# A change to a kernel

A Trainium2 kernel in raw Bass. Each change is traced through the code before it is run; then its result is given, and at the end why.

## The inputs

From the reference program:

~~~python
D_MODEL = 1024
BATCH = 1
SEQ = 256
DEPTH = 1
CTX_LEN = 256
GRID_W = 64
MIX_W = D_MODEL
F_W = MIX_W // 2
F_GROUPS = 4
F_GROUP_W = F_W // F_GROUPS
DN_W = MIX_W - F_W
DN_HEADS = 4
DK = DN_W // DN_HEADS
DV = DN_W // DN_HEADS
QK_W = DN_HEADS * DK
V_W = DN_HEADS * DV
CONV_CH = 2 * QK_W + V_W
W_IN = F_W + CONV_CH + V_W + 4 * DN_HEADS
CONV_K = 3
CHUNK = 64
N_GROUPS = 4
EXPERTS_PER_GROUP = 8
N_EXPERTS = N_GROUPS * EXPERTS_PER_GROUP
TOP_K = 2
D_EXPERT = D_MODEL // 2
MOE_BLOCK = 128
EPS = 1e-6
DEPTH_2 = 2
N_MEM = 256
ROPE_THETA = 500000.0
Q_BLOCK = 128
MLA_HEADS = 8
MLA_NOPE = 64
MLA_ROPE = 32
MLA_V = 64
MLA_Q_LORA = 384
MLA_KV_LORA = 256
SGU_GROUPS = 4
SGU_GROUP_DIM = 64
SGU_WIDTH = SGU_GROUPS * SGU_GROUP_DIM
SGU_CHUNK = 128
DIFF_HEADS = 4
DIFF_QK_DIM = 32
DIFF_V_DIM = 2 * DIFF_QK_DIM
DIFF_ROT = (2 * DIFF_QK_DIM) // 4 // 2
MIX_WIDTH = MLA_HEADS * MLA_V + SGU_WIDTH + DIFF_HEADS * DIFF_V_DIM
P_CQ = MLA_Q_LORA
P_CKV = MLA_KV_LORA
P_KR = MLA_ROPE
def setup_inputs(seed=0):
    out = dict(first_inputs(seed))
    for name, value in second_inputs(seed + 1).items():
        if name != "x":
            out[name + "_2"] = value
    return out
def setup_inputs(seed=0):
    import zlib
    import numpy as np
    out = dict(_drawn_inputs(seed))
    spreads = {}
    factors = {'c_ctx': 3.241,
     'b_mod': 3.002,
     'norm1_g': 4.751,
     'onorm_g': 5.153,
     'norm2_g': 4.104,
     'b_group': 34.559,
     'b_router': 6.402,
     'mla_cq_g_2': 8.0,
     'mla_ckv_g_2': 4.325,
     'diff_lam_k1_2': 3.22,
     'diff_lam_k2_2': 3.563,
     'ffn_conv_b_2': 5.746,
     'sgu_norm_g_2': 3.955,
     'sgu_b_s_2': 4.087,
     'diff_sub_g_2': 3.681}
    for name, (base, spread) in spreads.items():
        noise = np.random.default_rng([zlib.crc32(name.encode()), seed]).standard_normal(out[name].shape)
        drawn = base * np.exp(spread * noise) if base else spread * noise
        out[name] = jnp.asarray(drawn.astype(out[name].dtype))
    for name, factor in factors.items():
        out[name] = (out[name] * factor).astype(out[name].dtype)
    return out
~~~

## The kernel

This version passes the check below. Parts that the changes do not touch are left out, as marked.

~~~python
from contextlib import ExitStack
import concourse.bass as bass
from concourse import mybir
F32 = mybir.dt.float32
I32 = mybir.dt.int32
ALU = mybir.AluOpType
ACT = mybir.ActivationFunctionType
AX = mybir.AxisListType
P = 128
D = 1024
T = 256
TT = T // P
# ... lines 13 to 17 left out
GRID_R, GRID_W = 4, 64
# ... lines 19 to 23 left out
MLA_H, MLA_D, MLA_R = 8, 96, 32
DIFF_H = 4
XH = 4
N_FREQ = 24
# ... lines 28 to 30 left out
FFN_PAIRS = DFF // 256
# ... lines 32 to 84 left out
def trunk_kernel(nc, stream, par_d, row_d, cst_d, dft_d, xc_d, mem_d, pos_d, sguw_d, out_d):
    ctx = ExitStack()
    with ctx:
# ... lines 88 to 99 left out
        arena = sb("arena", [P, 19456])
# ... lines 101 to 114 left out
        def PR(name, *dims):
            o, n = PAR[name]
            return view(par, o, *(dims or (n,)))
        def RW(name, *dims):
            o, n = ROW[name]
            return view(row, o, *(dims or (n,)))
        ident, ones = C("ident"), C("ones")
# ... lines 122 to 130 left out
        def bank(b, *dims):
            n = 1
            for d in dims:
                n *= d
            k = -(-n // 512)
            v = ps[:, b:b + k, :].rearrange("p a b -> p (a b)")[:, 0:n]
            if len(dims) == 2:
                v = v.rearrange("p (a b) -> p a b", a=dims[0])
            elif len(dims) == 3:
                v = v.rearrange("p (a b c) -> p a b c", a=dims[0], b=dims[1])
            return v
        def over(a, shape, axis=1):
            return a.unsqueeze(axis).to_broadcast(shape)
        def wA(s, c, half, kc=KC):
            n = SLOT // kc
            return ring[:, s % SLOTS, c * n + half * P:c * n + half * P + P]
        def wB(s, c, lo, n, kc=KC, width=None):
# ... lines 148 to 162 left out
        ang, angk, cosx, sinx = S(TT, N_FREQ), S(TT, N_FREQ), S(TT, N_FREQ), S(TT, N_FREQ)
# ... lines 164 to 170 left out
        mx, nmx, rsum, rinv = S(2, 4), S(2, 4), S(2, 4), S(2, 4)
        lam_p, lam_s, nlam = S(2, 32), S(4), S(2)
        st8, st8b = S(8), S(8)
        def A(at, *dims):
            return view(arena, at, *dims)
# ... lines 176 to 211 left out
        cat = A(6656, KC, T)
        yb = A(8704, KC, T)
        cv = A(8704, 5, T)
        krt = A(9984, TT, 32)
        zt = A(10048, TT, 512)
        dt_ = A(11072, TT, 768)
        qt = A(12608, TT, 768)
        kc = A(14144, TT, 768)
        vt = A(15680, TT, 512)
        QT, KT = A(0, MLA_H, T), A(2048, MLA_H, T)
        rtmp = A(16704, 4, TT * 8 * 16)
        rtk = A(17728, 4, TT * 16)
        Pb = [A(16704, TT, T), A(17216, TT, T), A(13120, TT, T), A(13632, TT, T)]
# ... lines 225 to 232 stand in the diff
        km = A(6656, KC, T)
        cat2, yb2 = A(8704, KC, T), A(6656, KC, T)
        ca = A(8704, 2, 4, T)
        fT = A(10752, 2, 2, T)
        ld_par, ld_cst, ld_x, ld_mem, ld_dft, ld_sgu, out_done = [
            sem(n) for n in ("ld_par", "ld_cst", "ld_x", "ld_mem", "ld_dft", "ld_sgu", "out_done")]
        full = [sem(f"slot_full{i}") for i in range(SLOTS)]
        free = sem("slots_free")
        v_step, a_step, zeroed = sem("v_step"), sem("a_step"), sem("zeroed")
        sq_ok, ss_ps, h_ok, x_ok = sem("sq_ok"), sem("ss_ps"), sem("h_ok"), sem("x_ok")
        root_ok = sem("root_ok")
        silu_0, silu_c_ok, mod_ps, mods_ok = sem("silu_0"), sem("silu_c_ok"), sem("mod_ps"), sem("mods_ok")
        modrow_ok, modt_ps = sem("modrow_ok"), sem("modt_ps")
        proj_ps, proj_ev = sem("proj_ps"), sem("proj_ev")
# ... lines 247 to 250 left out
        gdn = {n: sem("gdn_" + n) for n in ("rows", "neg", "cm", "dd", "dn", "gb", "kk", "pre", "exp", "eq", "m", "ct", "u", "uc", "vv", "d",
                                            "tr", "tok", "nw", "nwc", "vn", "vnc", "st", "S")}
# ... lines 253 to 265 left out
        qk_ok, tq_ps, tq_ev = sem("qk_ok"), sem("tq_ps"), sem("tq_ev")
        sc_ps, max_ok, exp_ok, p_ok, pt_ps, pt_ev, o2_ps, o2_ev = [
            sem("at_" + n) for n in ("sc", "max", "exp", "p", "pt", "ptev", "o", "oev")]
        ln_ok, mix_ps, ob_ok = sem("ln_ok"), sem("mix_ps"), sem("ob_ok")
        ot_ok, tc_ps, cat_ok = sem("ot_ok"), sem("tc_ps"), sem("cat_ok")
# ... lines 271 to 314 left out
        def _(pool):
            pool.wait_ge(h_ok, 1)
            nc.gpsimd.memset(arena[:, 6144:12960], 0.0).then_inc(zeroed, 1)
            def tt(out, a, b, op=ALU.mult):
                return nc.gpsimd.tensor_tensor(out, a, b, op)
            pool.wait_ge(gdn_start, 1)
            for s in range(4):
# ... lines 322 to 330 left out
                for d in range(2):
                    if s:
                        pool.wait_ge(gdn["st"], 2 * s - 1 + d)
# ... lines 334 to 337 left out
                for v in range(1, len(LEVELS)):
                    for d in range(2):
# ... lines 340 to 343 left out
                        tt(bC[:, d], bM[:, d], over(C(f"lev{d}", 7, P)[:, v, :], full_h)).then_inc(gdn["cm"], 1)
        def new_step(eng, step):
            n = [0]
            def link(ins):
                n[0] += 1
                ins.then_inc(step, 1)
                eng.wait_ge(step, n[0])
            return link
        def new_signal(eng):
            counts = {}
            def signal(ins, s, wait=True):
                counts[s.name] = counts.get(s.name, 0) + 1
                ins.then_inc(s, 1)
                if wait:
                    eng.wait_ge(s, counts[s.name])
                return counts[s.name]
            return signal
        @block.tensor
        def _(pe):
# ... lines 363 to 365 left out
            jobs = [0]
            def mm(out, lhsT, rhs, start=True, stop=True, inc=None, tr=False, skip=False):
                if tr:
                    i = nc.tensor.transpose(out, lhsT, rhs)
                else:
                    i = nc.tensor.matmul(out, lhsT, rhs, start=start, stop=stop, skip_group_check=skip)
                if inc is not None:
                    i.then_inc(inc, 1)
                elif pend[0]:
                    i.then_inc(free2 if late[0] else free, pend[0])
                    pend[0] = 0
                return i
# ... lines 378 to 387 left out
            def job_bank():
                j = jobs[0]
                if j >= 4:
                    pe.wait_ge(proj_ev, j - 3)
# ... lines 392 to 420 left out
            with pe.Fori(0, S_MOD // SLOTS) as r:
                for k in range(SLOTS // 4):
# ... lines 423 to 432 left out
                    nc.tensor.transpose(bank(5, T)[:, 0:P], modrow[:, k, 0:P], ident).then_inc(free, 1)
# ... lines 434 to 467 left out
            pe.wait_ge(proj_ev, jobs[0])
# ... lines 469 to 478 left out
            for s in range(4):
# ... lines 480 to 498 left out
                for d in range(2):
                    pe.wait_ge(gdn["ct"], 2 * s + d + 1)
                    for hd in range(H1):
                        mm(bank(d, H1, P)[:, hd, :], bC[:, d, hd, :], ident, tr=True,
                           inc=gdn["u"] if hd == H1 - 1 else None)
# ... lines 504 to 517 left out
                for d in range(2):
                    for hd in range(H1):
                        mm(bank(d, H1, P)[:, hd, :], kT[:, hd, tiles[d] * P:tiles[d] * P + P], ident, tr=True)
                    for hd in range(H1):
                        mm(bank(6 + d, H1, P)[:, hd, :], vT[:, hd, tiles[d] * P:tiles[d] * P + P], ident, tr=True,
                           inc=gdn["tr"] if hd == H1 - 1 else None)
# ... lines 524 to 527 left out
                for d in range(2):
                    pe.wait_ge(gdn["nwc"], 2 * s + d + 1)
                    pe.wait_ge(gdn["S"], 2 * s + d + 1)
                    for hd in range(H1):
                        mm(bank(4 + d, H1, P)[:, hd, :], bT[:, d, hd, :], bD[:, d, hd, :], True, False)
                        mm(bank(4 + d, H1, P)[:, hd, :], bU[:, d, hd, :], bS[:, d, hd, :], False, True,
                           inc=gdn["vn"] if hd == H1 - 1 else None)
# ... lines 535 to 542 left out
            for k in range(2):
                mm(bank(2 + k, 512), ones, sqo[:, 2 * k:2 * k + 2, :].rearrange("p h t -> p (h t)"),
                   inc=o_ps if k else None)
# ... lines 546 to 565 left out
            pe.wait_ge(proj_ev, jobs[0])
            for t in range(TT):
                for c in range(KC):
                    mm(bank(2 * t, KC, P)[:, c, :], h2[:, c, t * P:t * P + P], ident, tr=True,
                       inc=tok_ps if c == KC - 1 else None)
# ... lines 571 to 582 left out
            with pe.Fori(0, rounds) as r:
                with pe.Fori(0, PAIRS) as i:
# ... lines 585 to 591 left out
                    for c in range(KC):
                        for t in range(TT):
                            mm(bank(0, KC, P)[:, c, :], h2tok[:, t, c * P:c * P + P],
                               sel[:, t].rearrange("p e n -> p (e n)"), t == 0, t == 1,
                               inc=g_ps if c % 4 == 3 and t else None)
                    pe.wait_ge(hG_ok, at(2, 3))
                    for j in range(4):
                        n = [arrive_moe(2 * j + e) for e in range(2)]
                        for c in range(KC):
                            if j == 0 and c == 4:
                                pe.wait_ge(hG_ok, at(2, 4))
                            for e in range(2):
                                last = c == KC - 1
# ... lines 605 to 613 left out
                    for k in range(4):
                        mm(bank(0, 4, P)[:, k, :], hid[:, k * P:k * P + P], ident, tr=True,
                           inc=tr_ps if k == 3 else None)
# ... lines 617 to 635 left out
            mm(bank(0, 1), ident, ident[:, 0:1], inc=moe_ps)
            sum_squares([(sq, range(KC))], T)
            for l in range(LAYERS):
# ... lines 639 to 650 left out
                    release()
                sum_squares([(sq, range(3)), (sq, range(3, 5))], T)
                pe.wait_ge(h_ok, norms[0])
                for k in range(2):
                    s = arrive()
                    for t in range(TT):
                        job_b(s, cv, t * P, 0, 384, kc=3, width=384)
                    release()
                s = arrive()
                for t in range(TT):
# ... lines 661 to 709 stand in the diff
                    for kt in range(TT):
# ... lines 711 to 746 stand in the diff
                    for c in range(2):
                        for t in range(TT):
                            mm(bank(6 + k, 2, T)[:, c, t * P:t * P + P], src[:, t, c * P:c * P + P], ident, tr=True,
                               inc=tc_ps if c and t else None)
                pe.wait_ge(cat_ok, 2 * l + 2)
                for k in range(4):
                    s = arrive()
                    for half in range(2):
                        job_a(s, half, cat, T)
# ... lines 756 to 777 left out
                pe.wait_ge(proj_ev, jobs[0])
                attention(range(12, 16))
                pe.wait_ge(o2_ev, 16 * l + 16)
# ... lines 781 to 788 left out
                def up(i):
# ... lines 790 to 792 left out
                    for w in range(2):
                        s = arrive()
                        for half in range(2):
                            for c in range(KC):
                                last = c == KC - 1
# ... lines 798 to 800 left out
                def down(i):
# ... lines 802 to 804 left out
                    for o in range(KC):
                        for k in range(2):
                            mm(bank(4 + o // 2, 2, T)[:, o % 2, :],
                               ring[:, s % SLOTS, k * 1024 + o * P:k * 1024 + o * P + P], fT[:, f % 2, k, :],
                               i == 0 and k == 0 and o % 2 == 0, False, skip=True,
                               inc=ffn_ps if i == FFN_PAIRS - 1 and k and o == KC - 1 else None)
# ... lines 811 to 819 left out
        def _(act):
# ... lines 821 to 824 left out
            signal = new_signal(act)
            jobs, norms = [0], [0]
            def take():
                act.wait_ge(proj_ps, jobs[0] + 1)
                jobs[0] += 1
                return (jobs[0] - 1) % 4
            def evac(dst, src, fn=ACT.Copy, done=True):
                i = A_(dst, src, fn)
                if done:
                    i.then_inc(proj_ev, 1)
            def squares(dst, src, after=None):
# ... lines 836 to 838 left out
                A_(dst, src, ACT.Square).then_inc(sq_ok, 1)
# ... lines 840 to 847 left out
            def root(dst, src, n):
                return A_(dst, src, ACT.Sqrt, scale=1.0 / n, bias=EPS)
            def norm_root(dst=rs[:, 0:T]):
                act.wait_ge(ss_ps, norms[0])
                root(dst, bank(4, T), D).then_inc(root_ok, 1)
            act.wait_ge(ld_par, 16)
            act.wait_ge(silu_0, 1)
            A_(silu_c[:, :, 0:2], PR("c", KC, 2), ACT.Silu).then_inc(silu_c_ok, 1)
# ... lines 856 to 860 left out
            root(rsA, bank(4, 2 * T), D).then_inc(root_ok, 1)
            act.wait_ge(rope_v, 1)
            A_(sinx, angk, ACT.Sin)
            A_(cosx, ang, ACT.Sin).then_inc(rope_a, 1)
            act.wait_ge(rope_v, 2)
            A_(lam_s, lam_s, ACT.Exp)
            A_(nega, RW("alog"), ACT.Exp).then_inc(rope_a, 1)
            with act.Fori(0, S_MOD // SLOTS) as r:
                for k in range(SLOTS // 4):
                    act.wait_ge(mod_ps, r * 3 + k + 1)
                    A_(modrow[:, k, :], bank(k, T), ACT.Copy).then_inc(modrow_ok, 1)
            b = take()
            evac(graw.rearrange("p t k -> p (t k)"), bank(b, 64))
            act.wait_ge(proj_ev, 1)
# ... lines 875 to 888 left out
            for j in range(16):
                b = take()
                if j < 12:
                    grid = padx[:, j, :].rearrange("p (r c) -> p r c", c=PW)[:, 1:1 + GRID_R, 1:1 + GRID_W]
                    src = bank(b, T) if j < 4 else bank(b, 2 * T)
                    if j >= 4:
                        evac(padc[:, j - 4, 1:1 + T], src[:, 0:T], done=False)
                        src = src[:, T:2 * T]
# ... lines 897 to 905 left out
                if j == 12:
                    act.wait_ge(l2_ps, 1)
                    root(rsk.rearrange("p h t -> p (h t)"), bank(4, 8 * T), 1).then_inc(root_ok, 1)
                if j == 14:
                    act.wait_ge(l2_ps, 2)
                    root(rsq.rearrange("p h t -> p (h t)"), bank(4, 4 * T), 1).then_inc(root_ok, 1)
            act.wait_ge(proj_ps, jobs[0])
            act.dma_start(dftT, dft_d).then_inc(ld_dft, 16)
            for g in range(4):
                act.wait_ge(four_ps, 2 * g + 1)
                A_(dftG[:, g % 2, :], bank(g % 2, 2 * T), ACT.Copy).then_inc(four_g, 1)
                act.wait_ge(four_ps, 2 * g + 2)
                A_(catF[:, g, :], bank(2 + g % 2, T), ACT.Copy).then_inc(four_cat, 1)
# ... lines 919 to 921 left out
            A_(et, et, ACT.Exp).then_inc(gate_a, 1)
            for s in range(4):
                for d in range(2):
                    act.wait_ge(gdn["pre"], 2 * s + d + 1)
                    A_(bC[:, d], bC[:, d], ACT.Exp).then_inc(gdn["exp"], 1)
                    if s >= 2:
                        A_(bQ[:, d], bank(d, H1, P), ACT.Exp).then_inc(gdn["eq"], 1)
                for v in range(1, len(LEVELS)):
                    for d in range(2):
                        act.wait_ge(gdn["u"], 14 * s + 2 * v + d + 1)
                        A_(bU[:, d], bank(d, H1, P), ACT.Copy).then_inc(gdn["uc"], 1)
                for d in range(2):
                    act.wait_ge(gdn["nw"], 2 * s + d + 1)
                    A_(bU[:, d], bank(2 + d, H1, P), ACT.Copy, scale=-1.0).then_inc(gdn["nwc"], 1)
                for d in range(2):
                    act.wait_ge(gdn["vn"], 2 * s + d + 1)
                    A_(bV[:, d], bank(4 + d, H1, P), ACT.Copy).then_inc(gdn["vnc"], 1)
# ... lines 939 to 941 left out
            root(rso.rearrange("p h t -> p (h t)"), bank(2, 4 * T), P).then_inc(root_ok, 1)
# ... lines 943 to 952 left out
            root(rs[:, T:2 * T], bank(5, T), D).then_inc(root_ok, 1)
# ... lines 954 to 956 left out
            A_(r4a, r4a, ACT.Exp)
            A_(r1v[:, 2], r1v[:, 2], ACT.Exp).then_inc(rt_a, 1)
            for t in range(TT):
                act.wait_ge(tok_ps, t + 1)
                A_(h2tok[:, t, :], bank(2 * t, D), ACT.Copy).then_inc(hG_ok, 1)
            act.wait_ge(rounds_ok, 1)
            rounds = act.value_load(rounds_i[0:1, 0:1], min_val=1, max_val=T // SLOTN)
            with act.Fori(0, rounds) as r:
                with act.Fori(0, PAIRS) as i:
                    def at(k, c):
                        return r * (PAIRS * k) + i * k + c
                    for k in range(2):
                        act.wait_ge(g_ps, at(2, 1 + k))
                        A_(hG[:, 4 * k:4 * k + 4, :], bank(k, 4, P), ACT.Copy).then_inc(hG_ok, 1)
                    act.wait_ge(gu_ps, at(1, 1))
                    A_(sg, bank(2, 512), ACT.Silu).then_inc(sg_ok, 1)
                    act.wait_ge(tr_ps, at(1, 1))
                    A_(hidT, bank(0, 4, P), ACT.Copy).then_inc(hidT_ok, 1)
                    act.wait_ge(y_ps, at(2, 1))
                    A_(ytok[:, 0:4, :], bank(2, 4, P), ACT.Copy).then_inc(ylow_ok, 1)
            act.wait_ge(x_ok, 2)
            squares(sq, xT[:, :, :])
            norm_root()
            for l in range(LAYERS):
                n0 = 3 + 7 * l
# ... lines 982 to 987 stand in the diff
                b = take()
                evac(krt, bank(b, TT, 32))
                act.wait_ge(proj_ev, jobs[0] - 1)
                squares(sq[:, 0:5, :], cv)
                for k in range(5):
                    b = take()
                    if k < 2:
                        evac(zt[:, :, k * T:k * T + T], bank(b, TT, T), ACT.Gelu_apprx_tanh)
                    else:
                        evac(dt_[:, :, (k - 2) * T:(k - 1) * T], bank(b, TT, T))
# ... lines 998 to 1004 stand in the diff
                        b = take()
                        evac(qt[:, t, k * 384:k * 384 + 384], bank(b, 384))
                for t in range(TT):
                    for n in range(2):
                        b = take()
                        src = bank(b, 4, P)
                        evac(kc[:, t, n * 384:n * 384 + 384].rearrange("p (h d) -> p h d", h=4)[:, :, 0:64],
                             src[:, :, 0:64], done=False)
# ... lines 1013 to 1044 stand in the diff
                    exps(units[0])
# ... lines 1046 to 1055 stand in the diff
                evac_squares(yb)
                def evac_km(chunks):
                    for j in chunks:
                        b = take()
                        evac(km[:, j, :], bank(b, T))
                evac_km(range(4))
                norm_root()
                evac_km(range(4, 6))
                squares(sq, xT[:, :, :], n0 + 3)
                evac_km(range(6, 8))
# ... lines 1066 to 1069 left out
                for j in range(8):
                    b = take()
                    evac(qm[:, j, :], bank(b, T))
# ... lines 1073 to 1089 left out
                A_(yb, bank(4, KC, T), ACT.Copy).then_inc(y_ok, 1)
# ... lines 1091 to 1097 left out
        def _(dve):
            V = nc.vector
            link = new_step(dve, v_step)
            signal = new_signal(dve)
            MUL, ADD, SUB, MAX = ALU.mult, ALU.add, ALU.subtract, ALU.max
            def tt(out, a, b, op=MUL):
                return V.tensor_tensor(out, a, b, op)
            def ts(out, a, s1, op0, s2=None, op1=None):
                return V.tensor_scalar(out, a, s1, s2, op0, op1) if op1 is not None else V.tensor_scalar(out, a, s1, None, op0)
# ... lines 1107 to 1109 left out
            def rstd(v):
                roots[0] += 1
                dve.wait_ge(root_ok, roots[0])
                link(V.reciprocal(v, v))
            V.memset(silu_c, 0.0).then_inc(silu_0, 1)
# ... lines 1115 to 1144 left out
            with dve.Fori(0, S_MOD // SLOTS) as r:
                for k in range(SLOTS // 4):
                    at = r * (2 * SLOTS) + 8 * k
                    dve.wait_ge(modt_ps, r * 3 + k + 1)
                    tt(mods[:, bass.ds(at, 8), :].rearrange("p (q h) v -> p h q v", h=2),
                       bank(5, 2, 4, 32)[:, :, :, 0:2],
                       PR("bmod")[:, bass.ds(at, 8)].rearrange("p (q h) -> p h q", h=2).unsqueeze(3)
                       .to_broadcast([P, 2, 4, 2]), ADD).then_inc(mods_ok, 1)
# ... lines 1153 to 1160 left out
            dve.wait_ge(proj_ev, 1)
# ... lines 1162 to 1170 left out
            for j in range(12):
                dve.wait_ge(proj_ev, 5 + j + 1)
                g = padx[:, j, :].rearrange("p (r c) -> p r c", c=PW)
                dst = qT[:, j, :] if j < 4 else (kT[:, j - 4, :] if j < 8 else vT[:, j - 8, :])
                dx = (dst if j < 4 else dst[:, T:2 * T]).rearrange("p (r c) -> p r c", c=GRID_W)
                taps = [4, 0, 1, 2, 3, 5, 6, 7, 8]
                for n, k in enumerate(taps):
                    src = g[:, k // 3:k // 3 + GRID_R, k % 3:k % 3 + GRID_W]
                    w = cw[:, k, j:j + 1]
                    ins = [ts(dx, src, w, MUL) if n == 0 else stt(dx, src, w, dx)]
                    if j >= 4 and n < 3:
                        k1 = [4, 3, 5][n]
                        src = padc[:, j - 4, k1 - 3:k1 - 3 + T]
# ... lines 1184 to 1201 left out
            for s in range(4):
# ... lines 1203 to 1207 left out
                for d in range(2):
                    dve.wait_ge(gdn["gb"], 2 * s + d + 1)
                    dve.wait_ge(gdn["neg"], 2 * s + d + 1)
                    tt(bC[:, d], bank(d, H1, P), bC[:, d], ADD).then_inc(gdn["pre"], 1)
# ... lines 1212 to 1233 left out
                for d in range(2):
                    dve.wait_ge(gdn["tr"], 2 * s + d + 1)
# ... lines 1236 to 1238 left out
                for d in range(2):
                    dve.wait_ge(gdn["st"], 2 * s + d + 1)
# ... lines 1241 to 1252 left out
            for c in range(KC):
                dve.wait_ge(proj_ev, 21 + c + 1)
# ... lines 1255 to 1274 left out
            dve.wait_ge(proj_ev, 30)
# ... lines 1276 to 1324 left out
            with dve.Fori(0, rounds) as r:
                with dve.Fori(0, PAIRS) as i:
# ... lines 1327 to 1337 left out
                    V.tensor_copy(selT, bank(1, T)).then_inc(selT_ok, 1)
                    dve.wait_ge(y_ps, at(2, 2))
                    V.tensor_copy(ytok[:, 4:8, :], bank(3, 4, P)).then_inc(yhigh_ok, 1)
                ts(rank, rank, -float(SLOTN), ADD).then_inc(rank_dn, 1)
# ... lines 1342 to 1345 left out
            signal(i, x_ok)
            pre_norm(xT, PR("final"))
            for l in range(LAYERS):
                n0 = 3 + 7 * l
                g0 = 16 * l
                e0 = 30 + 55 * l
                pre_norm(h, PR(f"mix_pre{l}"))
                rstd(rs)
                for c in range(5):
                    g = PR(f"cq{l}")[:, c:c + 1] if c < 3 else PR(f"ckv{l}")[:, c - 3:c - 2]
                    i = stt(cv[:, c, :], cv[:, c, :], g, rs[:, 0:T] if c < 3 else rs[:, T:2 * T], MUL, MUL)
                signal(i, h_ok)
                dve.wait_ge(proj_ev, e0 + 8)
# ... lines 1359 to 1365 stand in the diff
                link(tt(tmp, vv, vv))
# ... lines 1367 to 1373 stand in the diff
                    tt(t[2], x2, c)
                    link(tt(t[3], x1, s))
                    put = put or (lambda v: v)
                    tt(o1, put(t[0]), put(t[1]), SUB)
# ... lines 1378 to 1383 stand in the diff
                t8 = [rtmp[:, k].rearrange("p (t h d) -> p t h d", t=TT, h=8) for k in range(4)]
                i = rotate(qv[:, :, :, 64:80], qv[:, :, :, 80:96], table(cosx, 0, 16, 8), table(sinx, 0, 16, 8),
                           qv[:, :, :, 64:80], qv[:, :, :, 80:96], t8)
                signal(i, qk_ok)
                dve.wait_ge(proj_ev, e0 + 19)
                tk = [rtk[:, k].rearrange("p (t d) -> p t d", t=TT) for k in range(4)]
                i = rotate(krt[:, :, 0:16], krt[:, :, 16:32], cosx[:, :, 0:16], sinx[:, :, 0:16],
# ... lines 1391 to 1412 stand in the diff
                            i = ts(Pb[q][:, t, :], Pb[q][:, t, :], rinv[:, q, t:t + 1], MUL)
                    else:
                        link(ts(rinv[:, q, 2:4], rinv[:, q, 2:4], nlam[:, l:l + 1], MUL))
                        for t in range(TT):
                            i = ts(Pb[2 + q][:, t, :], Pb[2 + q][:, t, :], rinv[:, q, 2 + t:3 + t], MUL)
                        link(i)
# ... lines 1419 to 1447 stand in the diff
                i.then_inc(memn_ok, 1)
                post_norm(PR(f"mix_post{l}"))
                pre_norm(h, PR(f"mem_pre{l}"))
                attention(range(12, 16))
                post_norm(PR(f"mem_post{l}"), yb2)
                pre_norm(h, PR(f"ffn_pre{l}"))
                fw = PR(f"fconv{l}", 3, 44)
                for i_ in range(FFN_PAIRS):
                    f = FFN_PAIRS * l + i_
                    q = f % 2
                    dve.wait_ge(tap_ok, f + 1)
                    for side in range(2):
                        for k in range(4):
                            ch = 2 * i_ + k % 2 + 22 * (k // 2)
                            src = bank(2 * q + k // 2, 2, T)[:, k % 2, :]
                            dst = ca[:, q, k, 1:T] if side == 0 else ca[:, q, k, 0:T - 1]
                            src = src[:, 0:T - 1] if side == 0 else src[:, 1:T]
                            i = stt(dst, src, fw[:, 2 * side, ch:ch + 1], dst)
                        if side == 0:
                            link(i)
                    signal(i, conv2_ok, False)
# ... lines 1469 to 1568 left out
~~~

## The check

Each version is built for the chip and then run in the instruction-level simulator with its race detector on. The run must end, and the outputs must be finite and agree with the reference within bounds. A version can fail by a data race, a semaphore race, a deadlock, NaN or inf, wrong values, a read of memory that it has not written, or a refusal by the build. The simulator fills memory that was never written with NaN and refuses most reads of bytes that still belong to an earlier tile.

## Change 1, to the kernel above

~~~diff
--- before.py
+++ after.py
@@ -225,8 +225,8 @@
         PTb = [A(17728, TT, T), A(18240, TT, T)]
         ot = A(18752, TT, 256)
         dqT, dkT = A(8704, 2, T), A(9216, 2, T)
-        ob = A(12608, TT, 256)
-        sguw = A(14144, 4, P)
+        ob = A(8192, TT, 256)
+        sguw = A(3584, 4, P)
         memn = A(14656, KC, T)
         vm = A(10752, TT, D)
         qm = A(12800, KC, T)
@@ -661,49 +661,63 @@
                     for n in range(2):
                         job_b(s, cv[:, 3:5, :], t * P, n * 512, 512, kc=2, width=1024)
                 release()
+                pe.wait_ge(ld_sgu, 16 * (l + 1))
+                pe.wait_ge(ln_ok, 3 * l + 2)
+                for t in range(TT):
+                    for g in range(4):
+                        mm(bank(4, TT * 4, 64)[:, 4 * t + g, :], sguw[:, g, :], zt[:, t, 256 + 64 * g:256 + 64 * g + 64],
+                           inc=mix_ps if t and g == 3 else None)
                 tq0 = 10 * l
-                for k in range(10):
-                    if k >= 4:
-                        pe.wait_ge(tq_ev, tq0 + k - 3)
-                    if k == 0:
-                        pe.wait_ge(qk_ok, 3 * l + 1)
-                    if k == 4:
-                        pe.wait_ge(qk_ok, 3 * l + 2)
-                    if k == 8:
-                        pe.wait_ge(qk_ok, 3 * l + 3)
-                    if k < 8:
-                        src = qt if k < 4 else kc
+                def turn(k):
+                    if k >= 3:
+                        pe.wait_ge(tq_ev, tq0 + k - 2)
+                    b = 5 + k % 3
+                    if k < 2:
+                        for c in range(2):
+                            for t in range(TT):
+                                mm(bank(b, 2, T)[:, c, t * P:t * P + P],
+                                   dt_[:, t, k * 256 + c * P:k * 256 + c * P + P], ident, tr=True,
+                                   inc=tq_ps if c and t else None)
+                    else:
+                        src = qt if k < 6 else kc
                         for hh in range(2):
-                            hd = 2 * (k % 4) + hh
+                            hd = 2 * ((k - 2) % 4) + hh
                             for t in range(TT):
-                                mm(bank(4 + k % 4, 2, T)[0:MLA_D, hh, t * P:t * P + P],
+                                mm(bank(b, 2, T)[0:MLA_D, hh, t * P:t * P + P],
                                    src[:, t, hd * MLA_D:hd * MLA_D + MLA_D], ident, tr=True,
                                    inc=tq_ps if hh and t else None)
-                    else:
+                pe.wait_ge(qk_ok, 3 * l + 1)
+                for k in range(2):
+                    turn(k)
+                pe.wait_ge(qk_ok, 3 * l + 2)
+                for k in range(2, 6):
+                    turn(k)
+                pe.wait_ge(qk_ok, 3 * l + 3)
+                for k in range(6, 10):
+                    turn(k)
+                pe.wait_ge(proj_ev, jobs[0])
+                def scores(u):
+                    g = 16 * l + u
+                    if u < 4:
+                        if u >= 2:
+                            pe.wait_ge(exp_ok, g - 1)
                         for c in range(2):
                             for t in range(TT):
-                                mm(bank(4 + k % 4, 2, T)[:, c, t * P:t * P + P],
-                                   dt_[:, t, (k - 8) * 256 + c * P:(k - 8) * 256 + c * P + P], ident, tr=True,
-                                   inc=tq_ps if c and t else None)
-                pe.wait_ge(tq_ev, tq0 + 10)
-                def scores(g, q, u):
-                    if g >= 2:
-                        pe.wait_ge(exp_ok, g - 1)
-                    for c in range(2 if 8 <= u < 12 else 1):
+                                r = 64 * (u % 2) + 32 * c
+                                mm(bank(2 * (u % 2) + c, TT, T)[:, t, :], dqT[r:r + 32, u // 2, t * P:t * P + P],
+                                   dkT[r:r + 32, u // 2, :], inc=sc_ps if c and t else None)
+                    elif u < 12:
+                        pe.wait_ge(exp_ok, 16 * l + (3 if u < 6 else 4 if u < 8 else u - 3))
                         for t in range(TT):
-                            o = bank(2 * q + c, TT, T)[:, t, :]
-                            last = t == 1 and (c == 1 or not 8 <= u < 12)
-                            if u < 8:
-                                mm(o, QT[0:MLA_D, u, t * P:t * P + P], KT[0:MLA_D, u, :], inc=sc_ps if last else None)
-                            elif u < 12:
-                                r = 64 * (u % 2) + 32 * c
-                                mm(o, dqT[r:r + 32, (u - 8) // 2, t * P:t * P + P], dkT[r:r + 32, (u - 8) // 2, :],
-                                   inc=sc_ps if last else None)
-                            else:
-                                for dc in range(2):
-                                    mm(o, qm[:, 2 * (u - 12) + dc, t * P:t * P + P], km[:, 2 * (u - 12) + dc, :],
-                                       dc == 0, dc == 1, inc=sc_ps if last and dc else None)
-                def values(g, q, u):
+                            mm(bank(u % 4, TT, T)[:, t, :], QT[0:MLA_D, u - 4, t * P:t * P + P], KT[0:MLA_D, u - 4, :],
+                               inc=sc_ps if t else None)
+                    else:
+                        for t in range(TT):
+                            for dc in range(2):
+                                mm(bank(u % 4, TT, T)[:, t, :], qm[:, 2 * (u - 12) + dc, t * P:t * P + P],
+                                   km[:, 2 * (u - 12) + dc, :], dc == 0, dc == 1, inc=sc_ps if t and dc else None)
+                def turn_p(u):
+                    g, q = 16 * l + u, u % 2
                     pe.wait_ge(p_ok, g + 1)
                     if g >= 2:
                         pe.wait_ge(pt_ev, g - 1)
@@ -711,36 +725,39 @@
                         for t in range(TT):
                             mm(bank(4 + q, TT, T)[:, kt, t * P:t * P + P], Pb[q][:, t, kt * P:kt * P + P], ident,
                                tr=True, inc=pt_ps if kt and t else None)
+                def values(u):
+                    g, q = 16 * l + u, u % 2
                     pe.wait_ge(pt_ev, g + 1)
                     if g >= 2:
                         pe.wait_ge(o2_ev, g - 1)
-                    for k in range(1 if u < 8 else 2):
+                    for k in range(1 if 4 <= u < 12 else 2):
                         for kt in range(TT):
-                            if u < 8:
+                            if u < 4:
+                                mm(bank(6 + q, TT, 64)[:, k, :], PTb[q][:, kt, k * P:k * P + P],
+                                   dt_[:, kt, 512 + u * 64:512 + u * 64 + 64],
+                                   kt == 0, kt == 1, inc=o2_ps if kt and k else None)
+                            elif u < 12:
                                 r = 64 * (u % 2)
-                                mm(bank(6 + q, T)[r:r + 64, :], vt[:, kt, u * 64:u * 64 + 64], PTb[q][:, kt, :],
-                                   kt == 0, kt == 1, inc=o2_ps if kt else None)
-                            elif u < 12:
-                                mm(bank(6 + q, TT, 64)[:, k, :], PTb[q][:, kt, k * P:k * P + P],
-                                   dt_[:, kt, 512 + (u - 8) * 64:512 + (u - 8) * 64 + 64],
-                                   kt == 0, kt == 1, inc=o2_ps if kt and k else None)
+                                mm(bank(6 + q, T)[r:r + 64, :], vt[:, kt, (u - 4) * 64:(u - 4) * 64 + 64],
+                                   PTb[q][:, kt, :], kt == 0, kt == 1, inc=o2_ps if kt else None)
                             else:
                                 mm(bank(6 + q, TT, T)[:, k, :],
                                    vm[:, kt, (u - 12) * 256 + k * P:(u - 12) * 256 + k * P + P], PTb[q][:, kt, :],
                                    kt == 0, kt == 1, inc=o2_ps if kt and k else None)
                 def attention(units):
-                    scores(16 * l + units[0], units[0] % 2, units[0])
+                    for u in units[:2]:
+                        scores(u)
                     for u in units:
-                        if u + 1 in units:
-                            scores(16 * l + u + 1, (u + 1) % 2, u + 1)
-                        values(16 * l + u, u % 2, u)
+                        if u + 2 in units:
+                            scores(u + 2)
+                        turn_p(u)
+                        if u > units[0]:
+                            values(u - 1)
+                    values(units[-1])
+                pe.wait_ge(tq_ev, tq0 + 10)
+                pe.wait_ge(ob_ok, l + 1)
                 attention(range(12))
                 pe.wait_ge(o2_ev, 16 * l + 12)
-                pe.wait_ge(ld_sgu, 16 * (l + 1))
-                for t in range(TT):
-                    for g in range(4):
-                        mm(bank(4, TT * 4, 64)[:, 4 * t + g, :], sguw[:, g, :], zt[:, t, 256 + 64 * g:256 + 64 * g + 64],
-                           inc=mix_ps if t and g == 3 else None)
                 for k in range(2):
                     pe.wait_ge(ot_ok, 2 * l + k + 1)
                     src = ob if k == 0 else ot
@@ -982,6 +999,7 @@
                 g0 = 16 * l
                 squares(sq, xT[:, :, :], n0)
                 norm_root()
+                act.dma_start(sguw, sguw_d[l]).then_inc(ld_sgu, 16)
                 for j in range(5):
                     b = take()
                     evac(cv[:, j, :], bank(b, T))
@@ -998,7 +1016,7 @@
                 act.wait_ge(ss_ps, norms[0])
                 root(rs[:, 0:T], bank(4, T), 384)
                 root(rs[:, T:2 * T], bank(4, 2 * T)[:, T:2 * T], 256).then_inc(root_ok, 1)
-                act.wait_ge(ln_ok, 2 * l + 1)
+                act.wait_ge(ln_ok, 3 * l + 1)
                 root(st8b, st8b, 64).then_inc(root_ok, 1)
                 for k in range(2):
                     for t in range(TT):
@@ -1013,32 +1031,33 @@
                         evac(vt[:, t, n * 256:n * 256 + 256].rearrange("p (h d) -> p h d", h=4), src[:, :, 64:128])
                 for k in range(10):
                     act.wait_ge(tq_ps, 10 * l + k + 1)
-                    src = bank(4 + k % 4, 2, T)
-                    if k < 8:
-                        dst = (QT if k < 4 else KT)[0:MLA_D, 2 * (k % 4):2 * (k % 4) + 2, :]
+                    src = bank(5 + k % 3, 2, T)
+                    if k < 2:
+                        A_(dqT if k == 0 else dkT, src, ACT.Copy).then_inc(tq_ev, 1)
+                    else:
+                        dst = (QT if k < 6 else KT)[0:MLA_D, 2 * ((k - 2) % 4):2 * ((k - 2) % 4) + 2, :]
                         A_(dst, src[0:MLA_D], ACT.Copy).then_inc(tq_ev, 1)
-                    else:
-                        A_(dqT if k == 8 else dkT, src, ACT.Copy).then_inc(tq_ev, 1)
-                act.dma_start(sguw, sguw_d[l]).then_inc(ld_sgu, 16)
                 def exps(u):
                     g, q = g0 + u, u % 2
                     act.wait_ge(max_ok, g + 1)
-                    scale = (MLA_D if u < 8 else 32 if u < 12 else 256) ** -0.5
-                    n = 4 if 8 <= u < 12 else 2
-                    for k in range(n):
-                        i = A_(Pb[2 * (k // 2) + q][:, k % 2, :], bank(2 * q + k // 2, TT, T)[:, k % 2, :], ACT.Exp,
+                    scale = (32 if u < 4 else MLA_D if u < 12 else 256) ** -0.5
+                    for k in range(4 if u < 4 else 2):
+                        b = 2 * q + k // 2 if u < 4 else u % 4
+                        i = A_(Pb[2 * (k // 2) + q][:, k % 2, :], bank(b, TT, T)[:, k % 2, :], ACT.Exp,
                                bias=nmx[:, q, k:k + 1], scale=scale, accum_out=rsum[:, q, k:k + 1])
                     i.then_inc(exp_ok, 1)
-                def outs(u):
+                def turned(u):
                     g, q = g0 + u, u % 2
                     act.wait_ge(pt_ps, g + 1)
                     A_(PTb[q], bank(4 + q, TT, T), ACT.Copy).then_inc(pt_ev, 1)
+                def outs(u):
+                    g, q = g0 + u, u % 2
                     act.wait_ge(o2_ps, g + 1)
-                    if u < 8:
+                    if u < 4:
+                        A_(ot[:, :, u * 64:u * 64 + 64], bank(6 + q, TT, 64), ACT.Copy).then_inc(o2_ev, 1)
+                    elif u < 12:
                         r = 64 * (u % 2)
-                        A_(cat[r:r + 64, u // 2, :], bank(6 + q, T)[r:r + 64, :], ACT.Copy).then_inc(o2_ev, 1)
-                    elif u < 12:
-                        A_(ot[:, :, (u - 8) * 64:(u - 8) * 64 + 64], bank(6 + q, TT, 64), ACT.Copy).then_inc(o2_ev, 1)
+                        A_(cat[r:r + 64, (u - 4) // 2, :], bank(6 + q, T)[r:r + 64, :], ACT.Copy).then_inc(o2_ev, 1)
                     else:
                         A_(cat2[:, 2 * (u - 12):2 * (u - 12) + 2, :], bank(6 + q, TT, T), ACT.Copy).then_inc(o2_ev, 1)
                 def attention(units):
@@ -1046,10 +1065,14 @@
                     for u in units:
                         if u + 1 in units:
                             exps(u + 1)
-                        outs(u)
+                        turned(u)
+                        if u > units[0]:
+                            outs(u - 1)
+                        if u == 6:
+                            act.wait_ge(ln_ok, 3 * l + 3)
+                            root(st8, st8, 64).then_inc(root_ok, 1)
+                    outs(units[-1])
                 attention(range(12))
-                act.wait_ge(ln_ok, 2 * l + 2)
-                root(st8, st8, 64).then_inc(root_ok, 1)
                 for k in range(2):
                     act.wait_ge(tc_ps, 2 * l + k + 1)
                     A_(cat[:, 4 + 2 * k:6 + 2 * k, :], bank(6 + k, 2, T), ACT.Copy).then_inc(cat_ok, 1)
@@ -1359,7 +1382,7 @@
                 vv = zt[:, :, 256:512].rearrange("p t (g c) -> p t g c", g=4)
                 s8 = [P, TT, 4, 64]
                 st, stb = [x.rearrange("p (t g) -> p t g", t=TT) for x in (st8, st8b)]
-                tmp = A(16704, TT, 4, 64)
+                tmp, tmp2 = A(16704, TT, 4, 64), A(14656, TT, 4, 64)
                 link(V.tensor_reduce(st, vv, axis=AX.X, op=ADD))
                 link(ts(st8, st8, 1.0 / 64, MUL))
                 link(tt(vv, vv, st.unsqueeze(3).to_broadcast(s8), SUB))
@@ -1367,7 +1390,7 @@
                 signal(V.tensor_reduce(stb, tmp, axis=AX.X, op=ADD), ln_ok)
                 rstd(st8b)
                 link(tt(vv, vv, stb.unsqueeze(3).to_broadcast(s8)))
-                link(tt(zt[:, :, 256:512], zt[:, :, 256:512], over(RW(f"sgu_g{l}"), [P, TT, 256])))
+                signal(tt(zt[:, :, 256:512], zt[:, :, 256:512], over(RW(f"sgu_g{l}"), [P, TT, 256])), ln_ok)
                 def rotate(x1, x2, c, s, o1, o2, t, put=None):
                     tt(t[0], x1, c)
                     tt(t[1], x2, s)
@@ -1378,6 +1401,12 @@
                     return tt(o2, put(t[2]), put(t[3]), ADD)
                 def table(v, lo, n, k):
                     return v[:, :, lo:lo + n].unsqueeze(2).to_broadcast([P, TT, k, n])
+                dve.wait_ge(proj_ev, e0 + 11)
+                dv = dt_[:, :, 0:512].rearrange("p t (u d) -> p t u d", d=32)
+                t16 = [rtmp[:, k].rearrange("p (t h d) -> p t h d", t=TT, h=16) for k in range(4)]
+                i = rotate(dv[:, :, :, 0:8], dv[:, :, :, 8:16], table(cosx, 16, 8, 16), table(sinx, 16, 8, 16),
+                           dv[:, :, :, 0:8], dv[:, :, :, 8:16], t16)
+                signal(i, qk_ok)
                 dve.wait_ge(proj_ev, e0 + 15)
                 qv = qt.rearrange("p t (h d) -> p t h d", d=MLA_D)
                 kv = kc.rearrange("p t (h d) -> p t h d", d=MLA_D)
@@ -1391,22 +1420,24 @@
                            kv[:, :, :, 64:80], kv[:, :, :, 80:96], tk,
                            lambda v: v.unsqueeze(2).to_broadcast([P, TT, 8, 16]))
                 signal(i, qk_ok)
-                dv = dt_[:, :, 0:512].rearrange("p t (u d) -> p t u d", d=32)
-                t16 = [rtmp[:, k].rearrange("p (t h d) -> p t h d", t=TT, h=16) for k in range(4)]
-                i = rotate(dv[:, :, :, 0:8], dv[:, :, :, 8:16], table(cosx, 16, 8, 16), table(sinx, 16, 8, 16),
-                           dv[:, :, :, 0:8], dv[:, :, :, 8:16], t16)
-                signal(i, qk_ok)
+                dve.wait_ge(mix_ps, l + 1)
+                mixv = bank(4, TT * 4, 64)
+                obv = ob.rearrange("p t (g c) -> p (t g) c", g=4)
+                for t in range(TT):
+                    i = tt(obv[:, 4 * t:4 * t + 4, :], mixv[:, 4 * t:4 * t + 4, :], over(PR(f"sgu_b{l}"), [P, 4, 64], 2), ADD)
+                signal(i, ob_ok)
+                signal(tt(ob, ob, zt[:, :, 0:256]), ot_ok)
                 def maxima(u):
                     g, q = g0 + u, u % 2
                     dve.wait_ge(sc_ps, g + 1)
-                    n = 4 if 8 <= u < 12 else 2
-                    scale = (MLA_D if u < 8 else 32 if u < 12 else 256) ** -0.5
-                    link(V.tensor_reduce(mx[:, q, 0:n], bank(2 * q, n, T), axis=AX.X, op=MAX))
+                    n = 4 if u < 4 else 2
+                    scale = (32 if u < 4 else MLA_D if u < 12 else 256) ** -0.5
+                    link(V.tensor_reduce(mx[:, q, 0:n], bank(2 * q if u < 4 else u % 4, n, T), axis=AX.X, op=MAX))
                     signal(ts(nmx[:, q, 0:n], mx[:, q, 0:n], -scale, MUL), max_ok, False)
                 def normalize(u):
                     g, q = g0 + u, u % 2
                     dve.wait_ge(exp_ok, g + 1)
-                    n = 4 if 8 <= u < 12 else 2
+                    n = 4 if u < 4 else 2
                     link(V.reciprocal(rinv[:, q, 0:n], rsum[:, q, 0:n]))
                     if n == 2:
                         for t in range(TT):
@@ -1419,29 +1450,26 @@
                         for t in range(TT):
                             i = stt(Pb[q][:, t, :], Pb[q][:, t, :], rinv[:, q, t:t + 1], Pb[2 + q][:, t, :])
                     i.then_inc(p_ok, 1)
+                otv = ot.rearrange("p t (h c) -> p t h c", h=4)
                 def attention(units):
-                    maxima(units[0])
+                    for u in units[:2]:
+                        maxima(u)
                     for u in units:
-                        if u + 1 in units:
-                            maxima(u + 1)
                         normalize(u)
+                        if u + 2 in units:
+                            maxima(u + 2)
+                        if u == 5:
+                            dve.wait_ge(o2_ev, g0 + 4)
+                            link(tt(tmp2, otv, otv))
+                            signal(V.tensor_reduce(st, tmp2, axis=AX.X, op=ADD), ln_ok)
+                        if u == 7:
+                            rstd(st8)
+                            link(ts(st8, st8, 1.0 - (0.8 - 0.6 * 2.718281828459045 ** (-0.3 * l)), MUL))
+                            link(tt(otv, otv, st.unsqueeze(3).to_broadcast(s8)))
+                            signal(tt(ot.rearrange("p t (h c) -> p (t h) c", h=4),
+                                      ot.rearrange("p t (h c) -> p (t h) c", h=4),
+                                      over(RW(f"sub_g{l}"), [P, TT * 4, 64])), ot_ok)
                 attention(range(12))
-                dve.wait_ge(mix_ps, l + 1)
-                mixv = bank(4, TT * 4, 64)
-                obv = ob.rearrange("p t (g c) -> p (t g) c", g=4)
-                for t in range(TT):
-                    i = tt(obv[:, 4 * t:4 * t + 4, :], mixv[:, 4 * t:4 * t + 4, :], over(PR(f"sgu_b{l}"), [P, 4, 64], 2), ADD)
-                link(i)
-                signal(tt(ob, ob, zt[:, :, 0:256]), ot_ok)
-                dve.wait_ge(o2_ev, g0 + 12)
-                otv = ot.rearrange("p t (h c) -> p t h c", h=4)
-                link(tt(tmp, otv, otv))
-                signal(V.tensor_reduce(st, tmp, axis=AX.X, op=ADD), ln_ok)
-                rstd(st8)
-                link(ts(st8, st8, 1.0 - (0.8 - 0.6 * 2.718281828459045 ** (-0.3 * l)), MUL))
-                link(tt(otv, otv, st.unsqueeze(3).to_broadcast(s8)))
-                signal(tt(ot.rearrange("p t (h c) -> p (t h) c", h=4), ot.rearrange("p t (h c) -> p (t h) c", h=4),
-                          over(RW(f"sub_g{l}"), [P, TT * 4, 64])), ot_ok)
                 g = PR(f"mem_kv{l}")
                 for c in range(KC):
                     i = ts(memn[:, c, :], memN[:, c, :], g[:, c:c + 1], MUL)
~~~

### Trace

1. Hunks in order.
- `ob` moves from arena 12608 to 8192 (512 words); `sguw` moves from 14144 to 3584 (512 words).
- PE: the SGU mix matmuls (bank 4, `mix_ps`) go before the transposes. `turn` uses banks 5 to 7, with diff q/k first. `scores` runs diff as units 0-3 and MLA as 4-11, two units ahead. `turn_p` and `values` are split.
- ACT: the `sguw` DMA is issued at layer start; `ln_ok` goes to three per layer.
- ACT: transpose evacuations are reordered; `turned` and `outs` are split; the `st8` root runs inside attention at u == 6.
- DVE: adds `tmp2` at 14656 and a third `ln_ok` signal. The diff rotate moves earlier and the SGU gating goes before attention.
- DVE: maxima run two ahead and the diff sub-norm runs at u == 5 and 7. The block after attention goes away, with its waits on `mix_ps` and `o2_ev, g0 + 12`.

2. Does the new `ob` collide with `cat`? `cat = A(6656, KC, T)` covers 6656-8704, so `ob` (8192-8704) lies on chunks 6 and 7. MLA outputs write chunks `(u - 4) // 2`, which are 0-3. After attention, k = 0 transposes `ob` into chunks 4-5 and k = 1 transposes `ot` into 6-7. ACT writes 6-7 only after `tc_ps` reaches `2 * l + 2`, which a later PE matmul increments. The Trainium skill says matmuls complete in program order, so the reads of `ob` are finished. This closes.

3. Does the new `sguw` collide with `KT`? `KT` is 2048-4096, and heads 6 and 7 start at 2048 + 6*256 = 3584, exactly `sguw`. ACT writes those heads at k = 9 after `tq_ps` 10l+10. The mix matmuls precede every transpose on PE, so the weights have been read. PE waits `ld_sgu, 16 * (l + 1)` before reading them. Issuing the DMA after `norm_root()` places it behind the preceding layer's work by way of `ss_ps`; the address of any other user of 3584 sits in lines left out.

4. Mix and bank 4. PE waits `ln_ok, 3 * l + 2`. DVE raises this after `rstd(rs)` and `rstd(st8b)`, so ACT's roots over bank 4 are complete. DVE then reads bank 4 after `mix_ps` l+1 and raises `ob_ok`. PE waits `ob_ok, l + 1` before attention reuses bank 4 in `turn_p`. Closed.

5. Transpose order. Evacuations in a layer: `cv` 5, `krt` 1, `zt` 2, `dt_` 3. That gives `e0 + 11` for the new diff wait, which is correct. `qk_ok` then rises in the order diff, q, k, matching 3l+1, +2, +3. With three banks, `turn(3)` reuses bank 5 after `tq_ev` tq0+1. `dqT` at 8704 lies over `cv`, but PE's jobs on `cv` precede the transposes whose `tq_ps` ACT awaits. Closed.

6. Score banks. Unit 2 reuses banks 0-1 after `exp_ok` 16l+1. Units 4 and 5 use banks 0 and 1 after 16l+3, so unit 2 is finished. Units 6 and 7 wait for 16l+4, so unit 3 is finished. Unit 8 waits for 16l+5, freeing unit 4's bank 0; unit 11 waits for 16l+8, freeing unit 7's bank 3. DVE's maxima over a bank precede ACT's exp by `max_ok`. Closed.

7. Could the embedded sub-norm deadlock? At u = 5 DVE waits `o2_ev` g0+4. ACT performs `outs(3)` in its u = 4 turn, after `turned(4)`, which needs only `normalize(4)`. DVE then raises `ln_ok` 3l+3. ACT at u = 6 needs `exps(7)`, whose maximum DVE issued at u = 5, and `turned(6)`, from `normalize(6)`. It then roots `st8`, and DVE at u = 7 proceeds. No cycle. `Pb[q]` is rewritten by `exps(u + 2)` only after `turned(u)` waited `pt_ps`. `nmx[q]` is rewritten only after `exp_ok` of unit u.

8. Is `tmp2` safe? It covers 14656-15168, inside `kc` (14144-15680). The `kc` transposes precede the scores on PE, and DVE has waited `sc_ps` for those units. It stays below `vt` at 15680. Closed.

9. What waits went with the removed DVE tail? The old `dve.wait_ge(o2_ev, g0 + 12)` stood before the `memn` writes. `memn = A(14656, KC, T)` covers 14656-16704; KC = 1024/128 = 8 chunks of 256. `vt = A(15680, TT, 512)` covers 15680-16704, so chunks 4-7 of `memn` are exactly `vt`.

PE reads `vt` in `values(u)` through u = 11 by `vt[:, kt, (u - 4) * 64:(u - 4) * 64 + 64]`. Does anything still hold DVE until then?

10. Last trip, l = 0. DVE's u = 11 calls `normalize(11)`, waits `exp_ok` 12, scales `Pb[1]` and raises `p_ok` 12. No `maxima(13)` follows, since 13 is not in units. The next DVE lines are `g = PR(f"mem_kv{l}")` and `i = ts(memn[:, c, :], memN[:, c, :], g[:, c:c + 1], MUL)`; the hunk prints them adjacent, with no wait.

PE's u = 11 runs `turn_p(11)` only after `p_ok` 12, then `values(10)`, then `values(11)` after `pt_ev` 12. DVE's last `o2_ev` wait is g0+4 and its last `root_ok` wait is at u = 7. Neither covers units 10 and 11.

11. Addresses. For u = 10, kt = 0, PE reads words 15680+384 = 16064 to 16128. Chunk 5 of `memn` is 15936-16192, so DVE overwrites those words. For u = 11, kt = 1, PE reads 15680+512+448 = 16640 to 16704, inside chunk 7 (16448-16704). The write and these reads are unordered in both directions. The Trainium skill says engines run in parallel, joined only by semaphores. The suspicion stands: a write-after-read race on `vt`, in both layers.

12. Remaining places. `ot` is normalised on DVE after `o2_ev` g0+4 and read by PE after `ot_ok` 2l+2. The tail transposes use banks 6 and 7 after PE's own `o2_ev` 16l+12. Neither adds a fault.

13. Ranking: the `memn` over `vt` race is the one fault found, and it is missing an edge on every schedule. Values could also go wrong, but the race detector should meet the unordered access first, in layer 0. The forecast is a data race in SBUF.

Verdict before the run: it fails with a data race (chance of passing: 4 in 100).

### Result

The version failed with a data race.

~~~text
RaceCondition: Single-core race (core 0)
WRITE(arena) without proper synchronization with prior op READ(arena) which is PE instruction #3507, but this WRITE is only synchronized with PE instructions through #3502.
Prior Instruction I-3022 :  PE Matmult wait:S[at_oev]>=8 out=[dt.float32@ps_set+265728:[[4096, 64], [1, 256]]] in=[dt.float32@arena_set+18240:[[19456, 128], [1, 256]], dt.float32@arena_set+16000:[[19456, 128], [1, 64]]] start_tensor_calc=True stop_tensor_calc=False tile_size=(128, 64) tile_position=(0, 64) 
Current Instruction I-8188 : DVE TensorScalarPtr out=[dt.float32@arena_set+15936:[[19456, 128], [1, 256]]] in=[dt.float32@arena_set+5888:[[19456, 128], [1, 256]], dt.float32@par_set+655:[[1095, 128], [1, 1]]] op0=AluOpType.mult reverse0=False op1=AluOpType.bypass reverse1=False apply_transpose=False is_tensor_scalar_addr=False is_scalar_tensor_tensor=False is_tensor_tensor_scan=False negate_second_output=False 
~~~

## Trying a fix

Steps 9 to 11 found this race. The message's read at 16000 is `vt` for unit 9, 15680+320, also unordered; the write at 15936 is `memn` chunk 5. A repair must restore the DVE wait for all twelve `o2_ev` counts before the first `memn` write.

~~~diff
--- before.py
+++ after.py
@@ -1471,4 +1471,5 @@
                                       over(RW(f"sub_g{l}"), [P, TT * 4, 64])), ot_ok)
                 attention(range(12))
+                dve.wait_ge(o2_ev, g0 + 12)
                 g = PR(f"mem_kv{l}")
                 for c in range(KC):
~~~

Count `g0 + 12` arrives only after ACT's `outs(11)`, which waits for `o2_ps` of the last `vt` matmul, so every `vt` read precedes the `memn` writes in both layers. No deadlock follows: after `p_ok` for unit 11 neither PE nor ACT needs DVE to finish that unit. The remaining risk is a second fault hidden so far, likeliest around `sguw` at 3584, whose other users' addresses are left out. Chance of passing: 88 in 100.

The patched version passed the check.

The pass confirms that the restored wait removes the race and that no second fault shows; the patched version was not run on a chip. It cures the fault. "A repair must restore the DVE wait for all twelve `o2_ev` counts before the first `memn` write" is too strong: only chunks 4-7 lie on `vt`, so a wait before chunk 4 would suffice. The patch gives up overlapping the first four chunks with the last units.

## Why change 1 failed

The deciding rule is from the architecture page of the Trainium skill: engines run in parallel, and unsynchronised access to the same memory is a real hazard. Before the change, DVE's wait in the block after attention kept the normalised memory rows off `vt` until ACT had reported the last unit. A chip could therefore feed those rows into the MLA values; not run.

The trace in hindsight. The forecast was right, by the real cause. Steps 9 to 11 decided it, and they hold.

Steps 10 and 11 are incomplete. They name units 10 and 11, while unit 9 is also uncovered, because `exp_ok` 12 carries ACT's order only through `outs(8)`; the message names unit 9. Step 11's pairs, 16064 in chunk 5 and 16640 in chunk 7, are correct but not the pair reported.

Step 3 left open the other users of 3584, whose addresses sit in left-out lines. The pass of the patched version found no fault there or in the closures of steps 2 to 8, in the simulator only. Step 12 named no second fault.

To carry over. When a block moves into or ahead of a loop, list the waits that are dropped or weakened with it and check whether one of them also ordered a later access to memory that another engine uses, as `o2_ev` at `g0 + 12` protected `vt` from `memn`.
